# A change to a kernel

A Trainium2 kernel in raw Bass. Each change is traced through the code before it is run; then its result is given, and at the end why.

## The inputs

From the reference program:

~~~python
D_MODEL = 1024
BATCH = 1
SEQ = 512
DEPTH = 2
DEC_BATCH = 1
DEC_SEQ = 512
PAST_LEN = 128
GRID_W = 64
EPS = 1e-6
MLA_HEADS = 8
QK_NOPE = 64
QK_ROPE = 32
V_DIM = 64
Q_LORA = 256
KV_LORA = 256
ROPE_THETA = 10000.0
ATTN_BLOCK = 128
MLA_WIDTH = MLA_HEADS * V_DIM
NA_HEADS = 8
NA_DIM = 64
NA_WIN_H = 8
NA_WIN_W = 16
NA_WIDTH = NA_HEADS * NA_DIM
MIX0_WIDTH = MLA_WIDTH + NA_WIDTH
IN0_SIZES = (Q_LORA, KV_LORA, QK_ROPE, NA_WIDTH, NA_WIDTH, NA_WIDTH, MIX0_WIDTH)
IN0_WIDTH = sum(IN0_SIZES)
ML_HEADS = 4
ML_INNER = 2 * D_MODEL
ML_DIM = ML_INNER // ML_HEADS
ML_CONV = 5
QKV_BLOCK = 4
QKV_NB = ML_INNER // QKV_BLOCK
ML_CHUNK = 128
N_EVEN = (DEPTH + 1) // 2
N_ODD = DEPTH // 2
kernel_name = 'hybrid_mla_natten_mlstm_encoder'
~~~

The reference program's inputs, by name, type and shape:

~~~text
x_prompt: float32 [1, 512, 1024]
x_sample: float32 [1, 512, 1024]
c_prompt: float32 [1, 1024]
c_sample: float32 [1, 1024]
g_norm: float32 [2, 1024]
w_ada: float32 [2, 1024, 3072]
b_ada: float32 [2, 3072]
g_final: float32 [1024]
w_in0: float32 [1, 1024, 3104]
g_qlat: float32 [1, 256]
g_kvlat: float32 [1, 256]
w_uq: float32 [1, 256, 768]
w_ukv: float32 [1, 256, 1024]
na_rpb: float32 [1, 8, 15, 31]
w_out0: float32 [1, 1024, 1024]
w_in1: float32 [1, 1024, 4096]
conv_w: float32 [1, 5, 2048]
conv_b: float32 [1, 2048]
w_q: float32 [1, 512, 4, 4]
w_k: float32 [1, 512, 4, 4]
w_v: float32 [1, 512, 4, 4]
w_gate: float32 [1, 6144, 16]
b_gate: float32 [1, 16]
g_mh: float32 [1, 2048]
skip: float32 [1, 2048]
w_out1: float32 [1, 2048, 1024]
~~~

## The kernel

This version passes the check below. Parts that the changes do not touch are left out, as marked.

~~~python
from collections import namedtuple
import concourse.bass as bass
from concourse import mybir
F32 = mybir.dt.float32
F32R = mybir.dt.float32r
ALU = mybir.AluOpType
ACT = mybir.ActivationFunctionType
AX = mybir.AxisListType
P = 128
D = 1024
T = 512
G = 2
DC = D // P
TM = T // P
EPS = 1e-6
LAT = 256
HEADS = 8
NOPE, ROPE, VD = 64, 32, 64
QK = NOPE + ROPE
NA_D = 64
GRID_W = 64
ROWS = T // GRID_W
WIN_W = 16
# ... lines 24 to 26 left out
HC = IC // ML_H
ML_D = INNER // ML_H
# ... lines 29 to 42 stand in the diff
CONST_EARLY = CONST["perm"][0]
FOLD_QKV, FOLD_GATE, FOLD_BIF, FOLD_W = 0, 3 * 64, 3 * 64 + 3 * 16 * 16, 3 * 64 + 3 * 16 * 16 + 2
B_LAT, B_NAQK, B_NAV, B_KR = 0, 4, 12, 16
# ... lines 46 to 48 left out
SLOTS = 3
# ... lines 50 to 62 stand in the diff
                           " dve_h act_h n_square n_gpsimd n_tensor n_rstd fin_tensor fin_rstd fin_scale fin_out")
# ... lines 64 to 66 left out
def trunk(nc, xs, rows_in, fold_in, w_ada, blocks_in, up_q, up_kv, rpb_pad, const_in, out):
    a_rows = nc.dram_tensor("a_rows", (2 * ML_H, T), F32, kind="Internal").ap()
# ... lines 69 to 75 stand in the diff
            sems[name] = nc.alloc_semaphore(name)
        return sems[name]
# ... lines 78 to 80 left out
    def take(n, at=None):
        lo = free[0] if at is None else at
        if at is None:
            free[0] += (n + 7) // 8 * 8
        assert lo + n <= 53200, (lo, n)
        return nc.alloc_sbuf_tensor_at(f"at_{lo}_{n}", [P, n], F32, offset=arena_at + 4 * lo)[:, :]
    def chunks(ap, w):
        return ap.rearrange("p (c w) -> p c w", w=w)
    def take_r(name, n, at=None):
        lo = free[0] if at is None else at
# ... lines 91 to 95 left out
    def cst(name, rows=P):
        a, b = CONST[name]
        return const[0:rows, a:b]
    ident = cst("ident")
# ... lines 100 to 121 left out
    LAYER = free[0]
# ... lines 123 to 135 left out
    W0 = LAYER
    N0 = W0 + 12 * T
# ... lines 138 to 147 left out
    assert free[0] <= N0
    uq_r = (chunks(take_r("uq_hi", 2 * 768, at=xT_lo), 768), chunks(take_r("uq_lo", 2 * 768, at=at_uq), 768))
    ukv_r = (chunks(take_r("ukv_hi", 2 * 1024, at=xT_lo + 2 * 768), 1024), chunks(take_r("ukv_lo", 2 * 1024, at=at_ukv), 1024))
    lat_r = (chunks(take_r("lat_hi", 4 * T, at=V0 + 4 * T), T), chunks(take_r("lat_lo", 4 * T, at=at_lat), T))
# ... lines 152 to 160 stand in the diff
    sq = chunks(take(2 * T, at=W0 + 4 * T), T)
    naq = pair("naq", N0, N0 + 4 * T, n=4)
    nak = pair("nak", N0 + 8 * T, N0 + 12 * T, n=4)
    def by_token(at):
# ... lines 165 to 171 stand in the diff
    t1 = chunks(take(3 * T, at=N0 + 16 * T), T)
    qpe = chunks(take(2 * T, at=htmp_lo), T)
    navT = chunks(take(2 * T, at=htmp_lo), T)
    lsq = chunks(take(4 * T, at=N0 + 20 * T), T)
    ada_q = [take(2 * T, at=V0 + n * T) for n in (2, 9)]
    ada_rows = take(T, at=acc_lo)
    nsq = chunks(take(2 * T, at=N0 + 22 * T), T)
# ... lines 179 to 184 left out
    nmx = take(64)
    rsum = take(64)
    rinv = take(64)
# ... lines 188 to 221 left out
    def ps(n):
        return PS[n // 2][:, n % 2 * T:n % 2 * T + T]
# ... lines 224 to 233 left out
    TURN_BANK = (5, 6, 6)
# ... lines 235 to 237 left out
    def ada_part(p, k, q, n):
        col = 2 * DC * p + 4 * q
# ... lines 240 to 263 left out
    def ada_add(dve, p):
        dve.wait_ge(sem("ada_T"), p + 1)
        lo = VA["bada"][0] + 2 * DC * p
        o = mod.rearrange("p l c g -> p (l c) g")[:, 2 * DC * p:2 * DC * (p + 1)].rearrange("p (q n) g -> p q n g", q=4)
        src = ps(TURN_BANK[p]).rearrange("p (n q r) -> p q n r", n=4, q=4)[:, :, :, 0:G]
        bias = vecA[:, lo:lo + 2 * DC].rearrange("p (q n) -> p q n", q=4).unsqueeze(3).to_broadcast([P, 4, 4, G])
# ... lines 270 to 354 left out
    def p_vector(dve):
# ... lines 356 to 361 left out
        def expand(c):
            for w in range(3):
                a = Araw[:, w, c, :].unsqueeze(1).to_broadcast([P, 32, 4])
                dve.tensor_tensor(X[:, w, c, :].rearrange("p (n i) -> p n i", i=4), a, blk, ALU.mult).then_inc(sem("p_X"), 1)
# ... lines 366 to 382 left out
        ada_add(dve, 0)
# ... lines 384 to 389 stand in the diff
        def wait_split(pe, b):
            pe.wait_ge(sem("w_lo"), at("w_lo", b + 1))
        def act_split(act, b):
# ... lines 393 to 399 left out
            act.activation(whi[:, n % PAIRS, :, cols], wring[:, n % SLOTS, :, cols], ACT.Copy).then_inc(sem("w_hi"), 1)
        def dve_split(dve, b):
# ... lines 402 to 405 left out
            if b == B_KR:
                dve.tensor_tensor(whi[:, n % PAIRS, :, ROPE:2 * ROPE], wring[:, n % SLOTS, :, 0:ROPE],
                                  whi[:, n % PAIRS, :, 0:ROPE].bitcast(F32), ALU.subtract).then_inc(sem("w_lo"), 1)
# ... lines 409 to 426 left out
                pool.wait_ge(sem("sq_done"), at("sq_done", DC * (n - 1) + c + 1))
                if c == 0:
                    pool.tensor_copy(acc, sqb[:, 0]).then_inc(sem("sq_added"), 1)
                else:
                    pool.wait_ge(sem("sq_added"), at("sq_added", (DC - 1) * (n - 1) + c))
                    pool.tensor_tensor(acc, acc, sqb[:, c % 2], ALU.add).then_inc(sem("sq_added"), 1)
        def pe_mean_square(pe, n, bank, sqb):
            pe.wait_ge(sem("sq_added"), at("sq_added", (DC - 1) * n))
            pe.matmul(ps(bank), cst("ones"), acc, start=True, stop=False)
            pe.wait_ge(sem("sq_done"), at("sq_done", DC * n))
            pe.matmul(ps(bank), cst("ones"), sqb[:, (DC - 1) % 2], start=False, stop=True).then_inc(sem("ms_full"), 1)
        def dve_h(dve, n, l, h, src, splits={}, which=range(DC + 1)):
# ... lines 439 to 451 left out
        def act_h(act, n, l, h, which=range(DC)):
# ... lines 453 to 503 left out
            pe.wait_ge(sem("sq_added"), at("sq_added", (DC - 1) * 2))
            pe.matmul(ps(bank), cst("ones"), acc, start=True, stop=False)
            pe.wait_ge(sem("sq_done"), at("sq_done", DC * 2))
            pe.matmul(ps(bank), cst("ones"), sq1[:, (DC - 1) % 2], start=False, stop=True).then_inc(sem("ms_full"), 1)
        def fin_rstd(act, bank):
            act.preload_act_table(ACT.Ln)
            act.wait_ge(sem("ms_full"), at("ms_full", 2))
            act.activation(y_rstd, ps(bank), ACT.Ln, bias=cst("eps"), scale=1.0 / D).then_inc(sem("fin_ms"), 1)
            act.wait_ge(sem("fin_ms"), at("fin_ms", 1))
            act.activation(y_rstd, y_rstd, ACT.Exp, scale=-0.5).then_inc(sem("fin_rs"), 1)
        def fin_scale(dve, j):
            dve.wait_ge(sem("fin_rs"), at("fin_rs", 1))
            dve.wait_ge(sem("x_gfin"), at("x_gfin", j + 1))
            dve.tensor_tensor(xT[:, j], xT[:, j], y_rstd, ALU.mult).then_inc(sem("fin_y"), 1)
# ... lines 518 to 521 left out
        def a_sync(sp):
            def latent_weights():
                sp.dma_start(uq, up_q).then_inc(sem("up_in"), 16)
                sp.dma_start(ukv, up_kv).then_inc(sem("up_in"), 16)
# ... lines 526 to 540 stand in the diff
                        sp.wait_ge(sem("p_fold"), IC)
                    else:
                        sp.wait_ge(sem("blk_done"), B_END * g + 1)
                    latent_weights()
                if g == 0 and 5 <= b < 5 + 2 * (HEADS + 1) and b % 2:
# ... lines 546 to 555 left out
            if g == 0:
                sp.wait_ge(sem("t2_out"), at("t2_out", 16 * HEADS))
            for n in range(2):
                sp.wait_ge(sem(f"sg_out{n}"), at(f"sg_out{n}", 16 * (DC // 2)))
            stream_weights(sp, B_OUT0)
        def a_gpsimd(pool):
# ... lines 562 to 572 stand in the diff
                    pe.wait_ge(sem("rstd_done"), at("rstd_done", 1))
                pe.wait_ge(sem("a_dve" if c % 2 else "a_act"), at("a_dve" if c % 2 else "a_act", 2 + c // 2 + 1))
                if c >= 2:
                    pe.wait_ge(sem("nav_out"), at("nav_out", c - 1))
                for m in range(TM):
                    last = pe.transpose(ps(7 if c % 2 else 4)[:, m * P:(m + 1) * P],
                                        navT[:, c % 2, m * P:(m + 1) * P], ident)
                last.then_inc(sem("nav_full"), 1)
            def bank_free(b):
                if b < B_NAQK:
                    pe.wait_ge(sem("a_dve" if b % 2 else "a_act"), at("a_dve" if b % 2 else "a_act", b // 2 + 1))
                elif b < B_NAV:
                    pe.wait_ge(sem("naqk_lo"), at("naqk_lo", b - B_NAQK + 1))
                elif b < B_KR:
                    pe.wait_ge(sem("a_dve" if b % 2 else "a_act"), at("a_dve" if b % 2 else "a_act", 2 + (b - B_NAV) // 2 + 1))
# ... lines 588 to 629 left out
        def a_vector(dve):
            for b in range(B_OUT0):
                if b < B_NAQK and b % 2:
                    dve.wait_ge(sem("blk_done"), at("blk_done", b + 1))
                    dve.tensor_copy(lat[:, b], ps(b % 4)).then_inc(sem("a_dve"), 1)
                if b == B_NAV + 3:
                    for n, rs in enumerate((lrs[:, 0], lrs[:, 1])):
                        dve.wait_ge(sem("lat_rstd"), at("lat_rstd", n + 1))
                        for c in range(2):
                            dve.scalar_tensor_tensor(lat[:, 2 * n + c], lat[:, 2 * n + c],
                                                     va("gkv" if n else "gq", c), rs, ALU.mult, ALU.mult)\
# ... lines 641 to 654 stand in the diff
                dve_split(dve, b + PAIRS)
                if B_GATE + 1 <= b < B_GATE + 5:
                    for e in range(2):
                        n = b - B_GATE - 1 + 4 * e
                        dve.wait_ge(sem("up_hi"), at("up_hi", 2 * (b - B_GATE - 1) + e + 1))
                        dve.tensor_tensor(up_pieces[n][2], up_pieces[n][0], up_pieces[n][1].bitcast(F32), ALU.subtract)\
                            .then_inc(sem("up_lo"), 1)
# ... lines 662 to 672 left out
        def a_scalar(act):
# ... lines 674 to 677 left out
            for b in range(B_OUT0):
                if b == 3 and g:
                    groups[g - 1].fin_rstd(act, FIN_BANK)
                if b == B_NAQK + 2:
                    for c in range(4):
                        act.wait_ge(sem("a_dve" if c % 2 else "a_act"), at("a_dve" if c % 2 else "a_act", c // 2 + 1))
                        act.activation(lsq[:, c], lat[:, c], ACT.Square).then_inc(sem("lat_sq"), 1)
                if b == B_NAV:
# ... lines 686 to 689 left out
                    for n in range(2):
                        act.wait_ge(sem("lat_ln"), at("lat_ln", n + 1))
                        act.activation(lrs[:, n], lnl[:, n], ACT.Exp, scale=-0.5).then_inc(sem("lat_rstd"), 1)
                if b < B_NAQK and b % 2 == 0:
                    act.wait_ge(sem("blk_done"), at("blk_done", b + 1))
                    act.activation(lat[:, b], ps(b % 4), ACT.Copy).then_inc(sem("a_act"), 1)
                if B_NAQK <= b < B_NAV:
# ... lines 697 to 708 stand in the diff
                if b >= B_GATE:
# ... lines 710 to 728 left out
                        act.activation(up_pieces[n][1], up_pieces[n][0], ACT.Copy).then_inc(sem("up_hi"), 1)
        QS = QK ** -0.5
        J_KR, J_QPE, J_QN, J_QR, J_KN, J_END = 0, 1, 3, 7, 9, 13
        def b_bank(n):
            return ps((n + 4) % 8 if n < 8 else n - 8)
        def b_scalar(act):
# ... lines 735 to 743 left out
            for h in range(4, HEADS):
                lo = 32 * (h % 4)
# ... lines 746 to 753 left out
        def b_vector(dve):
            if g == 0:
                dve.wait_ge(sem("const_in"), 16)
                dve.wait_ge(sem("t2_out"), 16 * HEADS)
# ... lines 758 to 760 left out
            dve.tensor_tensor(t0[0:ROPE, 2], b_bank(J_KR)[ROPE:2 * ROPE], cst("cos")[ROPE:2 * ROPE], ALU.mult).then_inc(sem("b_kt"), 1)
            dve.tensor_tensor(t1[0:ROPE, 2], b_bank(J_KR)[0:ROPE], cst("sin", ROPE), ALU.mult).then_inc(sem("b_t1"), 1)
# ... lines 763 to 765 left out
            for k in range(2):
                dve.wait_ge(sem("b_full"), at("b_full", J_QR + k + 1))
                dve.tensor_tensor(t1[:, k], b_bank(J_QR + k), cst("sin"), ALU.mult).then_inc(sem("b_t1"), 1)
# ... lines 769 to 772 left out
                else:
                    for h in range(4):
                        lo = 32 * h
# ... lines 776 to 786 left out
                pool.tensor_tensor(t0[:, k], qpe[:, k], cst("cos"), ALU.mult).then_inc(sem("b_t0"), 1)
# ... lines 788 to 791 left out
        def b_tensor(pe):
            pe.wait_ge(sem("up_lo"), at("up_lo", 8))
            if g == 0:
                pe.wait_ge(sem("const_in"), 16)
            for n in range(J_END):
# ... lines 797 to 809 left out
                elif J_QR <= n < J_KN:
                    pe.wait_ge(sem("b_act"), at("b_act", n - J_QR + 1))
                    last = pe.matmul(o, cst("perm"), qpe[:, n - J_QR], start=True, stop=True)
                else:
                    w, lo, c = (uq_r, 512 + (n - J_QPE) * P, 0) if n < J_QN else (uq_r, (n - J_QN) * P, 0) if n < J_QR \
                        else (ukv_r, (n - J_KN) * P, 2)
                    for k in range(2):
# ... lines 817 to 836 stand in the diff
                sp.dma_start(sg0[:, c % 2], sg_kept[c]).then_inc(sem(f"sg_in{c % 2}"), 16)
            sp.wait_ge(sem("b_rs"), at("b_rs", 1))
            for c in range(2):
# ... lines 840 to 854 stand in the diff
                    pe.wait_ge(sem("b_v"), at("b_v", m - 1))
                tok = slice(m * P, (m + 1) * P)
# ... lines 857 to 860 left out
            def score_pair(j):
                u, half = attention_pair(j)
                if j == 0:
                    pe.wait_ge(sem("b_qr"), at("b_qr", 4))
                    pe.wait_ge(sem("b_kpes"), at("b_kpes", HEADS - 1))
                    pe.wait_ge(sem("b_act"), at("b_act", 2 + HEADS))
# ... lines 867 to 874 left out
                if j >= 2:
                    pe.wait_ge(sem("c_exp"), at("c_exp", j - 1))
# ... lines 877 to 880 left out
                last.then_inc(sem("c_s"), 1)
            def score_quad(j):
                u, half = attention_pair(j)
                n = (u - HEADS) // 2
                if j == MLA_END:
# ... lines 886 to 900 stand in the diff
                    if j == 0:
                        pe.wait_ge(sem("b_kn_act"), at("b_kn_act", 4))
                    if j >= 1:
                        pe.wait_ge(sem("c_pd" if q else "c_pa"), at("c_pd" if q else "c_pa", j))
# ... lines 905 to 911 stand in the diff
                n = u // 2
                if j == 1:
# ... lines 914 to 928 stand in the diff
                if i < MLA_END:
                    score_pair(i)
                    if i < TM:
                        latent_values(i)
                elif i < HALVES and i % 2 == 0:
# ... lines 934 to 947 left out
        def c_vector(dve):
            def lo_o(c):
# ... lines 950 to 962 stand in the diff
                    if u < HEADS:
                        dve.tensor_reduce(nmx[:, 2 * i:2 * i + 2], ps2(i % 2).rearrange("p (e t) -> p e t", e=2), AX.X,
# ... lines 965 to 984 stand in the diff
                    if j >= 4:
                        dve.wait_ge(sem("c_pv"), at("c_pv", j - 3))
# ... lines 987 to 994 stand in the diff
                    act.wait_ge(sem("b_vf"), at("b_vf", i + 1))
                    act.activation(vmla[:, i], ps(V_BANK[i]).rearrange("p (h d) -> p h d", d=VD), ACT.Copy).then_inc(sem("b_v"), 1)
                if LT <= i < HALVES + LT:
                    j = i - LT
                    act.wait_ge(sem("c_t"), at("c_t", 2 * j + 1))
                    if j >= 4:
                        act.wait_ge(sem("c_pv"), at("c_pv", j - 3))
                    act.activation(PT[j % 4][:, 0:T], ps(4), ACT.Copy).then_inc(sem("c_pa"), 1)
                if i < HALVES:
                    u = attention_pair(i)[0]
                    act.wait_ge(sem("c_max"), at("c_max", i + 1))
                    if i == 3:
# ... lines 1007 to 1029 stand in the diff
            b = B_OUT0 + j
            if k == 0:
                wait_split(pe, b)
                if j == 0:
                    pe.wait_ge(sem("c_max"), at("c_max", HALVES))
                if j >= 4:
                    pe.wait_ge(sem("x_upd"), at("x_upd", j - 3))
            if j < 2:
                pe.wait_ge(sem("d_o"), at("d_o", k + 1))
# ... lines 1039 to 1082 left out
                    act.wait_ge(sem("sq_added"), at("sq_added", j - 1))
                act.activation(sq[:, j % 2], xT[:, j], ACT.Square).then_inc(sem("sq_done"), 1)
# ... lines 1085 to 1089 left out
        E_BANK, GATE_BANK = 4, 7
# ... lines 1091 to 1095 left out
                    pe.wait_ge(sem("e_conv"), at("e_conv", TAPS * (c - 2)))
# ... lines 1097 to 1136 left out
            act.wait_ge(sem("e_conv"), at("e_conv", TAPS * (c + 1)))
            act.activation(xc[:, c], yconv[:, c % 2], ACT.Silu, bias=va("convb", c)).then_inc(sem("e_xc"), 1)
        def dve_up(dve):
# ... lines 1140 to 1147 left out
            for c in range(IC):
                src, y = up_bank(c), yconv[:, c % 2]
# ... lines 1150 to 1152 left out
                    dve.wait_ge(sem("e_xc"), at("e_xc", c - 1))
                dve.tensor_scalar(y, src, vb("convw", 2 * IC + c), None, ALU.mult).then_inc(sem("e_conv"), 1)
                for n, t in enumerate((0, 1, 3, 4)):
                    d = t - 2
                    lo, hi = max(0, -d), T - max(0, d)
                    dve.wait_ge(sem("e_conv"), at("e_conv", TAPS * c + n + 1))
                    dve.scalar_tensor_tensor(y[:, lo:hi], src[:, lo + d:hi + d], vb("convw", t * IC + c),
                                             y[:, lo:hi], ALU.mult, ALU.add).then_inc(sem("e_conv"), 1)
# ... lines 1161 to 1163 left out
            pe.wait_ge(sem("e_xc"), at("e_xc", c0 + 2))
# ... lines 1165 to 1174 left out
            pe.matmul(ps(GATE_BANK)[0:40], cst("sel"), gate_part, start=True, stop=True).then_inc(sem("f_pe"), 1)
# ... lines 1176 to 1193 left out
                        sp.wait_ge(sem("u_z"), at("u_z", n - 1))
# ... lines 1195 to 1230 left out
        def e_gpsimd(pool):
            def split_x(h, c):
                n = h * HC + c
                pool.wait_ge(sem("e_xc"), at("e_xc", n + 1))
# ... lines 1235 to 1240 left out
            def masked(h):
# ... lines 1242 to 1244 left out
                for d in range(2):
                    mask = cst("dmf" if d else "dmb").unsqueeze(1).to_broadcast([P, TM, P])
# ... lines 1247 to 1262 left out
                    pool.tensor_tensor(xc[:, n], xc[:, n], sz[:, n % 2], ALU.mult).then_inc(sem("u_z"), 1)
# ... lines 1264 to 1295 left out
                    pe.wait_ge(sem("e_conv"), at("e_conv", TAPS * (IC + c - 4)))
# ... lines 1297 to 1309 left out
                    pe.wait_ge(sem("e_xc"), at("e_xc", n + 1))
# ... lines 1311 to 1384 left out
                    pe.wait_ge(sem("u_lo"), at("u_lo", c + 1))
# ... lines 1386 to 1427 left out
        def e_scalar(act):
# ... lines 1429 to 1463 left out
                    act.wait_ge(sem("u_z"), at("u_z", n + 1))
                    act.activation(u_H[0][:, n], xc[:, n], ACT.Copy).then_inc(sem("u_hi"), 1)
# ... lines 1466 to 1524 left out
            for b in range(B_TAIL + 1, B_END):
# ... lines 1526 to 1539 left out
                j, half = out1_block(b)
# ... lines 1541 to 1543 left out
                        act.wait_ge(sem("sq_added"), at("sq_added", (DC - 1) + j - 1))
                    act.activation(sq1[:, j % 2], xT[:, j], ACT.Square).then_inc(sem("sq_done"), 1)
                    act.wait_ge(sem("sq_done"), at("sq_done", DC + j + 1))
                    act.activation(xT[:, j], xT[:, j], ACT.Copy, scale=va("gfin", j)).then_inc(sem("x_gfin"), 1)
        def e_vector(dve):
# ... lines 1549 to 1580 left out
            def gate_columns():
                dve.wait_ge(sem("f_pe"), at("f_pe", 3))
                src = ps(GATE_BANK)[:, 0:64].rearrange("p (m k r) -> p m k r", m=4, k=2)
# ... lines 1584 to 1595 left out
            def weights(h, i):
# ... lines 1597 to 1600 left out
                for d in range(2):
                    lo, hi = reach(d, i)
# ... lines 1603 to 1613 left out
                lo, hi = i * P, (i + 1) * P
# ... lines 1615 to 1620 left out
            def stats(h, m):
                dve.wait_ge(sem("g_num"), at("g_num", 4 * h + m + 1))
                link(dve.bn_stats(bnst[:, 6 * m:6 * m + 6], ps(4 + m)))
                if h > 0:
                    dve.wait_ge(sem("g_rs"), at("g_rs", 4 * (h - 1) + m + 1))
                dve.bn_aggr(mv[:, m], bnst[:, 6 * m:6 * m + 6]).then_inc(sem("g_mv"), 1)
# ... lines 1627 to 1629 left out
                    dve.wait_ge(sem("u_hi"), at("u_hi", n + 1))
                    dve.tensor_tensor(u_H[1][:, n], xc[:, n], u_H[0][:, n].bitcast(F32), ALU.subtract)\
                        .then_inc(sem("u_lo"), 1)
# ... lines 1633 to 1699 left out
            for b in range(B_TAIL + 2, B_END):
# ... lines 1701 to 1706 left out
                j, half = out1_block(b)
# ... lines 1708 to 1752 left out
def constants():
    import numpy as np
    c = np.zeros((P, CONST_W), np.float32)
    def put(name, v, rows=P):
        a, b = CONST[name]
        c[0:rows, a:b] = v
    put("ident", np.eye(P))
    perm = np.zeros((P, P))
# ... lines 1761 to 1765 left out
    put("krsum", np.concatenate([np.tile(perm[0:ROPE, 0:ROPE], (2, 1)), np.tile(np.eye(ROPE), (2, 1))], axis=1), 2 * ROPE)
    put("ones", 1.0)
    inv = (np.float32(1.0) / (np.float32(10000.0) ** (np.arange(0, ROPE, 2, dtype=np.float32) / np.float32(ROPE)))).astype(np.float32)
    ang = (np.arange(T, dtype=np.float32)[:, None] * inv[None, :]).astype(np.float32)
    put("cos", np.tile(np.cos(ang).T, (8, 1)))
    put("sin", np.tile(np.sin(ang).T, (8, 1)))
# ... lines 1772 to 1780 stand in the diff
    put("eps", EPS)
    put("one", 1.0)
    put("mhalf", -0.5)
    sel = np.zeros((P, 40), np.float32)
# ... lines 1785 to 1791 left out
def vectors(a):
    import numpy as np
    rows = np.zeros((2 * P, P), np.float32)
    def put(at, v):
        v = v.reshape(-1, P)
        rows[at:at + len(v)] = v
    put(0, a["c_prompt"])
    put(8, a["c_sample"])
    for tile, name, key in ((VA, "gn", "g_norm"), (VA, "bada", "b_ada"), (VA, "gfin", "g_final"), (VA, "gq", "g_qlat"),
                            (VA, "gkv", "g_kvlat"), (VA, "convb", "conv_b"), (VB, "convw", "conv_w"), (VB, "gmh", "g_mh"),
                            (VB, "skip", "skip")):
        put((P if tile is VB else 0) + tile[name][0], a[key])
    return rows
def blocks(w_in0, w_out0, w_in1, w_out1):
# ... lines 1806 to 1809 left out
    for b in range(B_END):
# ... lines 1811 to 1826 left out
        else:
            j, half = out1_block(b)
# ... lines 1829 to 1835 left out
def folded(a):
    import numpy as np
    c = np.zeros((P, FOLD_W), np.float32)
    for w, key in enumerate(("w_q", "w_k", "w_v")):
        c[:, FOLD_QKV + 64 * w:FOLD_QKV + 64 * (w + 1)] = a[key][0].reshape(IC, P, 4).transpose(1, 0, 2).reshape(P, 64)
    c[:, FOLD_GATE:FOLD_BIF] = a["w_gate"][0].reshape(3 * IC, P, 16).transpose(1, 0, 2).reshape(P, 3 * IC * 16)
    c[0:8, FOLD_BIF:FOLD_W] = a["b_gate"][0].reshape(2, 2, 4).transpose(0, 2, 1).reshape(8, 2)
# ... lines 1843 to 1851 stand in the diff
    import concourse.bacc as bacc
    from concourse.bass_utils import run_bass_kernel_spmd
    a = {k: np.asarray(v) for k, v in inputs.items()}
    arrays = {
        "xs": np.stack([a[k][0].T.reshape(DC, P, T).transpose(1, 0, 2) for k in ("x_prompt", "x_sample")]),
# ... lines 1857 to 1869 left out
~~~

## The check

Each version is built for the chip and then run in the instruction-level simulator with its race detector on. The run must end, and the outputs must be finite and agree with the reference within bounds. A version can fail by a data race, a semaphore race, a deadlock, NaN or inf, wrong values, a read of memory that it has not written, or a refusal by the build. The simulator fills memory that was never written with NaN and refuses most reads of bytes that still belong to an earlier tile.

## Change 1, to the kernel above

~~~diff
--- before.py
+++ after.py
@@ -29,14 +29,14 @@
 TAPS = 5
 NEG = -1e30
 RPB_R, RPB_C = 15, 31
-PADW = 128
-BANDS = 14
+HALF_W = GRID_W // 8
+BLK_W = GRID_W // TM
 VA = dict(c=(0, 16), gn=(16, 32), bada=(32, 80), gfin=(80, 88), gq=(88, 90), gkv=(90, 92), convb=(92, 108))
 VB = dict(convw=(0, 80), gmh=(80, 96), skip=(96, 112))
 CONST = {}
 _at = 0
 for _n, _w in (("ident", P), ("blk", 32), ("ones", P), ("mf", 1), ("mb", 1), ("eps", 1), ("one", 1), ("mhalf", 1), ("pad", 3),
-               ("perm", P), ("cos", T), ("sin", T), ("dmf", P), ("dmb", P), ("band", GRID_W), ("sel", 40), ("krsum", 2 * ROPE)):
+               ("perm", P), ("cos", T), ("sin", T), ("dmf", P), ("dmb", P), ("band", 2 * BLK_W), ("edge", 2), ("sel", 40), ("krsum", 2 * ROPE)):
     CONST[_n] = (_at, _at + _w)
     _at += _w
 CONST_W = _at
@@ -50,13 +50,13 @@
 PAIRS = 2
 PER_GROUP = dict(
     a_act=4, a_dve=4, b_act=10, b_full=13, b_kn=4, b_kn_act=4, b_kpe=1, b_kpes=7, b_qr=4, b_qr_act=4, b_rs=1, b_kt=1, b_t0=2, b_t1=3, b_v=4, b_vf=4, blk_done=81,
-    c_exp=32, c_max=32, c_nrm=32, c_pa=32, c_pd=32, c_pv=32, c_ri=32, c_s=32, c_t=64, d_hi=8, d_o=8, d_tmp=8, e_conv=80, e_xc=16,
+    c_exp=24, c_max=24, c_nrm=24, c_pa=24, c_pd=24, c_pv=24, c_ri=24, c_s=24, c_t=48, d_hi=8, d_o=8, d_tmp=8, e_conv=80, e_xc=16,
     e_xm=16, f_colc=2, f_dve=9, f_pe=3, f_row=4, f_sc=4, fin_ms=1, fin_rs=1, fin_y=8, g_Am=8, g_D=56, g_P=32, g_Pn=16,
     g_ab=128, g_ar=16, g_dve=80, g_fac=32, g_hn=16, g_kf=16, g_kh=16, g_kk=16, g_mv=16, g_num=16, g_ph=16, g_pt=16, g_rs=16,
     g_s=16, g_skx=16, g_t=16, g_tr=16, g_u=16, g_v=16, g_vf=16, g_vh=16, g_xh=16, g_xs=16, h_hi=16, h_lo=16, h_scaled=16,
     kr_done=1, lat_ln=2, lat_ms=2, lat_ready=4, lat_rstd=2, lat_sq=4, ln_done=1, ms_full=2, naqk_hi=8, naqk_lo=8, nav_full=4, nav_out=4,
     nx_add=7, nx_ln=1, nx_ms=1, nx_sq=8, rstd_done=2, sg_done=8, sg_in0=64, sg_in1=64, sg_out0=64, sg_out1=64, shl=2,
-    sq_added=14, sq_done=16, t2_band=8, t2_in0=64, t2_in1=64, t2_out=128, t2_raw0=128, t2_raw1=128, up_hi=8, up_lo=8, u_hi=16, u_lo=16, u_z=16,
+    sq_added=14, sq_done=16, t2_band=8, t2_in0=48, t2_in1=48, t2_in2=32, t2_out=128, t2_raw0=64, t2_raw1=64, up_hi=8, up_lo=8, u_hi=16, u_lo=16, u_z=16,
     up_in=32, w_lo=81, x_back=16, x_gfin=8, x_out=16, x_upd=16, y_hi=8, y_lo=8, z_bias=1, z_in0=128, z_in1=128, z_norm=2,
     z_out0=128, z_out1=128, z_sg=16)
 Group = namedtuple("Group", "a_sync a_gpsimd a_tensor a_scalar a_vector e_sync e_gpsimd e_tensor e_scalar e_vector act_split dve_split stream_weights"
@@ -69,7 +69,7 @@
     z_kept = nc.dram_tensor("z_kept", (IC, P, T), F32, kind="Internal").ap()
     sg_kept = nc.dram_tensor("sg_kept", (DC, P, T), F32, kind="Internal").ap()
     x_kept = nc.dram_tensor("x_kept", (P, DC * T), F32, kind="Internal").ap()
-    t2_masked = nc.dram_tensor("t2_masked", (HEADS, P, BANDS * GRID_W), F32, kind="Internal").ap()
+    t2_masked = nc.dram_tensor("t2_masked", (HEADS, P, T), F32, kind="Internal").ap()
     sems = {}
     def sem(name):
         if name not in sems:
@@ -152,9 +152,8 @@
     up_pieces = [(w[:, k], w_r[0][:, k], w_r[1][:, k]) for w, w_r in ((uq, uq_r), (ukv, ukv_r)) for k in range(2)]
     up_pieces += [(lat[:, c], lat_r[0][:, c], lat_r[1][:, c]) for c in range(4)]
     Pt = take(8 * T, at=W0).rearrange("p (s u t) -> p s u t", s=4, t=T)
-    T2 = chunks(take(2 * 896, at=W0 + 8 * T), 896)
+    T2 = chunks(take(3 * T, at=W0 + 8 * T), T)
     PT = [take(2 * T, at=at) for at in (V0 + 4 * T, V0 + 6 * T, N0 + 16 * T, N0 + 18 * T)]
-    assert W0 + 8 * T + 2 * 896 <= N0
     sg_new = chunks(take(2 * T, at=V0), T)
     sg0 = chunks(take(2 * T, at=htmp_lo), T)
     otmp = [take(T, at=rstd_lo), take(T, at=acc_lo)]
@@ -165,7 +164,8 @@
         return take(4 * T, at=at).rearrange("p (m h d) -> p m h d", m=TM, h=HEADS)
     nav = by_token(N0 + 20 * T)
     vmla = by_token(V0)
-    T2raw = chunks(take(2 * 896, at=N0 + 16 * T), 896)
+    T2raw = chunks(take(T, at=N0 + 16 * T), T // 2)
+    T2new = chunks(take(2 * T, at=N0 + 17 * T), T)
     qcat = chunks(take(8 * T, at=Q0), T)
     kcat = chunks(take(8 * T, at=K0), T)
     t0 = chunks(take(3 * T, at=V0), T)
@@ -384,6 +384,32 @@
         dve.wait_ge(sem("mod_set"), 3)
         dve.wait_ge(sem("rstd_done"), 1)
         groups[0].dve_h(dve, 0, 0, h_A, xT, splits={1: 0, 2: 1})
+    def by_col(ap):
+        return ap.rearrange("p (r c) -> p r c", c=GRID_W)
+    def query_cols(ap, i):
+        if i == TM - 1:
+            return by_col(ap).rearrange("p r (u c) -> p r u c", c=HALF_W)[:, :, 0:8:7]
+        return by_col(ap)[:, :, BLK_W * i + HALF_W:BLK_W * (i + 1) + HALF_W]
+    def key_cols(ap, i):
+        v = by_col(ap).rearrange("p r (v c) -> p v r c", c=BLK_W)
+        return v[:, 0:TM:TM - 1] if i == TM - 1 else v[:, i:i + 2]
+    def by_block(ap):
+        return ap.rearrange("p (v r c) -> p r v c", v=TM, c=BLK_W)
+    def in_blocks(ap):
+        return by_col(ap).rearrange("p r (v c) -> p r v c", c=BLK_W)
+    def query_sources(ap):
+        return by_col(ap)[:, :, HALF_W:GRID_W - HALF_W].rearrange("p r (i c) -> p r i c", c=BLK_W), query_cols(ap, TM - 1)
+    def query_parts(ap):
+        return ap[:, 0:T - P].rearrange("p (i r c) -> p r i c", r=ROWS, c=BLK_W), \
+            ap[:, T - P:T].rearrange("p (r u c) -> p r u c", r=ROWS, c=HALF_W)
+    def source_pieces(ap):
+        x = by_col(ap)
+        return [x[:, :, BLK_W * i + HALF_W:BLK_W * (i + 1) + HALF_W] for i in range(TM - 1)] + [x[:, :, 0:HALF_W], x[:, :, GRID_W - HALF_W:GRID_W]]
+    def query_pieces(ap):
+        x = [ap[:, i * P:(i + 1) * P].rearrange("p (r c) -> p r c", c=BLK_W) for i in range(TM)]
+        return x[:TM - 1] + [x[TM - 1][:, :, 0:HALF_W], x[TM - 1][:, :, HALF_W:BLK_W]]
+    def stats(j):
+        return slice(2 * j, 2 * j + 2) if j < 2 * HEADS else slice(4 * j - 4 * HEADS, 4 * j - 4 * HEADS + 4)
     def group(g):
         def at(name, n):
             return PER_GROUP[name] * g + n
@@ -526,15 +552,13 @@
             def bias_tables(h):
                 if h < HEADS:
                     if h >= 2:
-                        sp.wait_ge(sem("t2_out"), at("t2_out", 16 * (h - 1)))
-                    for rr in range(2):
-                        src = bass.AP(tensor=rpb_pad.tensor, offset=h * RPB_R * PADW + (1 - rr) * PADW,
-                                      ap=[[1, GRID_W], [PADW, BANDS], [1, GRID_W]])
-                        sp.dma_start(T2raw[64 * rr:64 * rr + 64, h % 2].rearrange("p (e k) -> p e k", k=GRID_W), src)\
-                            .then_inc(sem(f"t2_raw{h % 2}"), 16)
+                        sp.wait_ge(sem("t2_band"), at("t2_band", h - 1))
+                    src = bass.AP(tensor=rpb_pad.tensor, offset=h * BLK_W * RPB_R * 2 * BLK_W,
+                                  ap=[[2 * BLK_W, ROWS], [RPB_R * 2 * BLK_W, BLK_W], [1, T // 2]])
+                    sp.dma_start(T2raw[:, h % 2], src).then_inc(sem(f"t2_raw{h % 2}"), 16)
                 if h >= 1:
                     sp.wait_ge(sem("t2_band"), at("t2_band", h))
-                    sp.dma_start(t2_masked[h - 1], T2raw[:, (h - 1) % 2]).then_inc(sem("t2_out"), 16)
+                    sp.dma_start(t2_masked[h - 1], T2new[:, (h - 1) % 2]).then_inc(sem("t2_out"), 16)
             for b in range(B_OUT0):
                 if b == 1:
                     if g == 0:
@@ -562,11 +586,20 @@
             if g:
                 return
             pool.wait_ge(sem("const_in"), 16)
-            band = cst("band").unsqueeze(1).to_broadcast([P, BANDS, GRID_W])
+            parts = [P, 2, ROWS, BLK_W]
+            band = cst("band").rearrange("p (b c) -> p b c", b=2).unsqueeze(2).to_broadcast(parts)
+            edge = cst("edge").unsqueeze(2).unsqueeze(3).to_broadcast(parts)
             for h in range(HEADS):
-                pool.wait_ge(sem(f"t2_raw{h % 2}"), at(f"t2_raw{h % 2}", 32 * (h // 2 + 1)))
-                t = T2raw[:, h % 2].rearrange("p (e k) -> p e k", k=GRID_W)
-                pool.tensor_tensor(t, t, band, ALU.add).then_inc(sem("t2_band"), 1)
+                pool.wait_ge(sem(f"t2_raw{h % 2}"), at(f"t2_raw{h % 2}", 16 * (h // 2 + 1)))
+                if h:
+                    pool.wait_ge(sem("t2_out"), at("t2_out", 16 * h))
+                t = T2raw[:, h % 2, ::-1].rearrange("p (k w) -> p k w", w=2 * BLK_W)
+                near = t.rearrange("p k (b c) -> p b k c", b=2)
+                wrap = t[:, :, HALF_W:HALF_W + BLK_W].unsqueeze(1).to_broadcast(parts)
+                for o, v, mask in ((0, near, band), (T // 2, wrap, edge)):
+                    new = T2new[:, h % 2, o:o + T // 2].rearrange("p (b k c) -> p b k c", b=2, c=BLK_W)
+                    last = pool.tensor_tensor(new, v, mask, ALU.add)
+                last.then_inc(sem("t2_band"), 1)
         def a_tensor(pe):
             def token_major(c):
                 if c == 0:
@@ -641,14 +674,15 @@
                                 .then_inc(sem("lat_ready"), 1)
                 if B_NAV <= b < B_KR and b % 2:
                     dve.wait_ge(sem("blk_done"), at("blk_done", b + 1))
-                    dve.tensor_copy(navT[:, (b - B_NAV) % 2], ps(b % 4)).then_inc(sem("a_dve"), 1)
+                    dve.tensor_copy(by_block(navT[:, (b - B_NAV) % 2]), in_blocks(ps(b % 4))).then_inc(sem("a_dve"), 1)
                 if B_NAQK <= b < B_NAV:
                     n = b - B_NAQK
                     dve.wait_ge(sem("naqk_hi"), at("naqk_hi", n + 1))
                     o = (naq if n < 4 else nak)
                     if n < 4:
-                        dve.scalar_tensor_tensor(naq[1][:, n], ps(b % 4), NA_D ** -0.5, naq[0][:, n].bitcast(F32),
-                                                 ALU.mult, ALU.subtract).then_inc(sem("naqk_lo"), 1)
+                        for lo, hi, scores in zip(query_pieces(naq[1][:, n]), query_pieces(naq[0][:, n].bitcast(F32)), source_pieces(ps(b % 4))):
+                            last = dve.scalar_tensor_tensor(lo, scores, NA_D ** -0.5, hi, ALU.mult, ALU.subtract)
+                        last.then_inc(sem("naqk_lo"), 1)
                     else:
                         dve.tensor_tensor(nak[1][:, n - 4], ps(b % 4), nak[0][:, n - 4].bitcast(F32), ALU.subtract)\
                             .then_inc(sem("naqk_lo"), 1)
@@ -697,12 +731,14 @@
                     n = b - B_NAQK
                     act.wait_ge(sem("blk_done"), at("blk_done", b + 1))
                     if n < 4:
-                        act.activation(naq[0][:, n], ps(b % 4), ACT.Copy, scale=NA_D ** -0.5).then_inc(sem("naqk_hi"), 1)
+                        for hi, scores in zip(query_parts(naq[0][:, n]), query_sources(ps(b % 4))):
+                            last = act.activation(hi, scores, ACT.Copy, scale=NA_D ** -0.5)
+                        last.then_inc(sem("naqk_hi"), 1)
                     else:
                         act.activation(nak[0][:, n - 4], ps(b % 4), ACT.Copy).then_inc(sem("naqk_hi"), 1)
                 if B_NAV <= b < B_KR and b % 2 == 0:
                     act.wait_ge(sem("blk_done"), at("blk_done", b + 1))
-                    act.activation(navT[:, (b - B_NAV) % 2], ps(b % 4), ACT.Copy).then_inc(sem("a_act"), 1)
+                    act.activation(by_block(navT[:, (b - B_NAV) % 2]), in_blocks(ps(b % 4)), ACT.Copy).then_inc(sem("a_act"), 1)
                 if b == B_KR:
                     act.wait_ge(sem("blk_done"), at("blk_done", b + 1))
                     act.activation(kr[0:2 * ROPE], ps(b % 4)[0:2 * ROPE], ACT.Copy).then_inc(sem("kr_done"), 1)
@@ -817,20 +853,23 @@
                         last = three(pe, o, (w[0][:, k, lo:lo + P], w[1][:, k, lo:lo + P]), (lat_r[0][:, c + k], lat_r[1][:, c + k]),
                                      k == 0, k == 1)
                 last.then_inc(sem("b_full"), 1)
-        HALVES = 2 * HEADS * 2
+        HALVES = 2 * HEADS + HEADS
         def attention_pair(j):
+            if j >= MLA_END:
+                return HEADS + j - MLA_END, 0
             quad, e = divmod(j, 2)
             return 2 * (quad // 2) + e, quad % 2
         LT, LV, LO = 3, 4, 5
-        MLA_END = HALVES // 2
+        MLA_END = 2 * HEADS
+        GATED = (8, 12, 16, 20, 22, 24, 26, 28)
         def s_bank(j):
             return 2 * (j % 2)
         V_BANK = (6, 7, 6, 7)
         def c_sync(sp):
             def bias(h):
-                if h >= 2:
-                    sp.wait_ge(sem("c_max"), at("c_max", MLA_END + 4 * ((h - 2) // 2) + 2 + h % 2 + 1))
-                sp.dma_start(T2[:, h % 2], t2_masked[h]).then_inc(sem(f"t2_in{h % 2}"), 16)
+                if h >= 3:
+                    sp.wait_ge(sem("c_max"), at("c_max", MLA_END + h - 2))
+                sp.dma_start(T2[:, h % 3], t2_masked[h]).then_inc(sem(f"t2_in{h % 3}"), 16)
             def gate(c):
                 if c >= 2:
                     sp.wait_ge(sem("d_tmp"), at("d_tmp", c - 1))
@@ -840,15 +879,17 @@
                 gate(c)
             sp.wait_ge(sem("b_full"), at("b_full", J_END))
             sp.wait_ge(sem("b_v"), at("b_v", TM))
-            for h in range(2):
+            for h in range(3):
                 bias(h)
             sp.dma_start(xT, xs[g]).then_inc(sem("xT_in"), 16)
             for c in range(2, 5):
                 gate(c)
-            for h in range(2, HEADS):
+            for h in range(3, 7):
                 bias(h)
-                if h % 2:
-                    gate(5 + (h - 3) // 2)
+            gate(5)
+            bias(7)
+            gate(6)
+            gate(7)
         def c_tensor(pe):
             def latent_values(m):
                 if m >= 2:
@@ -886,15 +927,16 @@
                     pe.wait_ge(sem("c_exp"), at("c_exp", j))
                 else:
                     pe.wait_ge(sem("c_max"), at("c_max", j))
-                for m in range(2):
-                    col = (2 * half + m) * P
+                for m in range(TM):
                     for s, (a, b) in enumerate(((0, 0), (0, 1), (1, 0))):
                         for e in range(2):
                             r = 64 * e
-                            last = pe.matmul(ps(s_bank(j + e) + m), naq[a][r:r + 64, n, col:col + P], nak[b][r:r + 64, n],
-                                             start=(s == 0), stop=(s == 2))
-                            if m == 1 and s == 2:
+                            o = ps(s_bank(j + e) + m // 2)[:, 2 * P * (m % 2):2 * P * (m % 2 + 1)]
+                            last = pe.matmul(o.rearrange("p (b r c) -> p b r c", b=2, c=BLK_W), naq[a][r:r + 64, n, m * P:(m + 1) * P],
+                                             key_cols(nak[b][r:r + 64, n], m), start=(s == 0), stop=(s == 2))
+                            if m == TM - 1 and s == 2:
                                 last.then_inc(sem("c_s"), 1)
+            NEAR = ((3, 0), (0, 0)), ((1, 1), (2, 0)), ((0, 1), (1, 0)), ((2, 1), (3, 1))
             def turn(j):
                 pe.wait_ge(sem("c_nrm"), at("c_nrm", j + 1))
                 for q in range(2):
@@ -905,7 +947,8 @@
                     for s in (2 * q, 2 * q + 1):
                         for e in range(2):
                             col = 2 * P * (s % 2) + P * e
-                            last = pe.transpose(ps(4 + q)[:, col:col + P], Pt[:, j % 4, e, s * P:(s + 1) * P], ident)
+                            m, k = (e, s) if j < MLA_END else (NEAR[s][e][0] // 2, 2 * (NEAR[s][e][0] % 2) + NEAR[s][e][1])
+                            last = pe.transpose(ps(4 + q)[:, col:col + P], Pt[:, j % 4, m, k * P:(k + 1) * P], ident)
                     last.then_inc(sem("c_t"), 1)
             def values_of_two(j):
                 u, half = attention_pair(j)
@@ -914,15 +957,33 @@
                     pe.wait_ge(sem("b_v"), at("b_v", TM))
                 if half == 0 and n >= 2:
                     pe.wait_ge(sem("d_tmp"), at("d_tmp", n - 1))
-                v = vmla if u < HEADS else nav
                 pe.wait_ge(sem("c_pa"), at("c_pa", j + 1))
+                if u >= HEADS:
+                    near_values(j, n)
+                    return
                 for s in range(TM):
                     if s == 2:
                         pe.wait_ge(sem("c_pd"), at("c_pd", j + 1))
                     for e in range(2):
                         last = pe.matmul(ps(6 + n % 2)[64 * e:64 * e + 64, 2 * P * half:2 * P * half + 2 * P],
-                                         v[:, s, (2 * n + e) % HEADS], PT[(j - 1 + e) % 4][:, 2 * P * s:2 * P * s + 2 * P],
+                                         vmla[:, s, 2 * n + e], PT[(j - 1 + e) % 4][:, 2 * P * s:2 * P * s + 2 * P],
                                          start=(s == 0), stop=(s == TM - 1))
+                        if s == TM - 1:
+                            last.then_inc(sem("c_pv"), 1)
+            def near_values(j, n):
+                for s, v in enumerate((0, 2, 1, 3)):
+                    if s == 2:
+                        pe.wait_ge(sem("c_pd"), at("c_pd", j + 1))
+                    for e in range(2):
+                        o = ps(6 + n % 2)[64 * e:64 * e + 64]
+                        w = nav[:, v, (2 * n + e) % HEADS]
+                        if v % 3:
+                            parts = [(by_col(o)[:, :, BLK_W * v - HALF_W:BLK_W * v + 3 * HALF_W].rearrange("p r (i c) -> p i r c", c=BLK_W), 0, 2)]
+                        else:
+                            parts = [(query_cols(o, NEAR[s][k][0]), k, k + 1) for k in range(2)]
+                        for q, lo, hi in parts:
+                            last = pe.matmul(q, w, PT[(j - 1 + e) % 4][:, 2 * P * s + P * lo:2 * P * s + P * hi],
+                                             start=(s == 0 and lo == 0), stop=(s == TM - 1 and lo == 1))
                         if s == TM - 1:
                             last.then_inc(sem("c_pv"), 1)
             for i in range(HALVES + LV):
@@ -950,13 +1011,13 @@
                 dve.wait_ge(sem("d_hi"), at("d_hi", c + 1))
                 dve.tensor_tensor(o_D[1][:, c], otmp[c % 2], o_D[0][:, c].bitcast(F32), ALU.subtract).then_inc(sem("d_o"), 1)
             for i in range(HALVES + 7):
-                if i >= 8 and i % 4 == 0:
-                    c = i // 4 - 2
-                    dve.wait_ge(sem("c_pv"), at("c_pv", 4 * c + 4))
+                if i in GATED:
+                    c = GATED.index(i)
+                    dve.wait_ge(sem("c_pv"), at("c_pv", i - LV))
                     dve.wait_ge(sem(f"sg_in{c % 2}"), at(f"sg_in{c % 2}", 16 * (c // 2 + 1)))
                     dve.tensor_tensor(otmp[c % 2], ps(6 + c % 2), sg0[:, c % 2], ALU.mult).then_inc(sem("d_tmp"), 1)
-                if i >= 10 and i % 4 == 2:
-                    lo_o(i // 4 - 2)
+                if i - 2 in GATED:
+                    lo_o(GATED.index(i - 2))
                 if i < HALVES:
                     u, half = attention_pair(i)
                     dve.wait_ge(sem("c_s"), at("c_s", i + 1))
@@ -965,20 +1026,19 @@
                                           ALU.max, negate=True).then_inc(sem("c_max"), 1)
                     else:
                         h = u - HEADS
-                        if half == 0:
-                            dve.wait_ge(sem(f"t2_in{h % 2}"), at(f"t2_in{h % 2}", 16 * (h // 2 + 1)))
+                        dve.wait_ge(sem(f"t2_in{h % 3}"), at(f"t2_in{h % 3}", 16 * (h // 3 + 1)))
                         dve.wait_ge(sem("c_t"), at("c_t", 2 * (i - 3)))
-                        for e in range(2):
-                            col = 6 - 2 * (2 * half + e)
-                            bias = T2[:, h % 2].rearrange("p (e k) -> p e k", k=GRID_W)[:, col:col + ROWS, ::-1]
-                            last = dve.tensor_tensor_reduce(chunks(Pt[:, i % 4, e], GRID_W),
-                                                            chunks(ps(s_bank(i) + e), GRID_W), bias, -1.0, 3.0e38,
-                                                            ALU.add, ALU.min, nmx[:, 2 * i + e:2 * i + e + 1])
+                        for m in range(TM):
+                            lo, wrap = 2 * P * (m % 2), 2 * P * (m // (TM - 1))
+                            n = stats(i).start + m
+                            last = dve.tensor_tensor_reduce(Pt[:, i % 4, m // 2, lo:lo + 2 * P], ps(s_bank(i) + m // 2)[:, lo:lo + 2 * P],
+                                                            T2[:, h % 3, wrap:wrap + 2 * P], -1.0, 3.0e38,
+                                                            ALU.add, ALU.min, nmx[:, n:n + 1])
                         last.then_inc(sem("c_max"), 1)
                 if 1 <= i < HALVES + 1:
                     j = i - 1
                     dve.wait_ge(sem("c_exp"), at("c_exp", j + 1))
-                    dve.reciprocal(rinv[:, 2 * j:2 * j + 2], rsum[:, 2 * j:2 * j + 2]).then_inc(sem("c_ri"), 1)
+                    dve.reciprocal(rinv[:, stats(j)], rsum[:, stats(j)]).then_inc(sem("c_ri"), 1)
                 if LT <= i < HALVES + LT:
                     j = i - LT
                     dve.wait_ge(sem("c_t"), at("c_t", 2 * j + 2))
@@ -987,8 +1047,8 @@
                     dve.tensor_copy(PT[j % 4][:, T:2 * T], ps(5)).then_inc(sem("c_pd"), 1)
         def c_scalar(act):
             for i in range(HALVES + LO + 1):
-                if i >= 9 and i % 4 == 1:
-                    c = i // 4 - 2
+                if i - 1 in GATED:
+                    c = GATED.index(i - 1)
                     act.wait_ge(sem("d_tmp"), at("d_tmp", c + 1))
                     act.activation(o_D[0][:, c], otmp[c % 2], ACT.Copy).then_inc(sem("d_hi"), 1)
                 if i < TM:
@@ -1007,23 +1067,23 @@
                         act.wait_ge(sem("b_vf"), at("b_vf", TM))
                     if i >= 4:
                         act.wait_ge(sem("c_t"), at("c_t", 2 * (i - 3)))
-                    for e in range(2):
-                        n = 2 * i + e
+                    for m, n in enumerate(range(stats(i).start, stats(i).stop)):
                         if u < HEADS:
-                            last = act.activation(Pt[:, i % 4, e], ps(s_bank(i) + e), ACT.Exp, bias=nmx[:, n:n + 1],
+                            last = act.activation(Pt[:, i % 4, m], ps(s_bank(i) + m), ACT.Exp, bias=nmx[:, n:n + 1],
                                                   accum_out=rsum[:, n:n + 1])
                         else:
-                            last = act.activation(Pt[:, i % 4, e], Pt[:, i % 4, e], ACT.Exp, bias=nmx[:, n:n + 1],
-                                                  scale=-1.0, accum_out=rsum[:, n:n + 1])
+                            near = Pt[:, i % 4, m // 2, 2 * P * (m % 2):2 * P * (m % 2 + 1)]
+                            last = act.activation(near, near, ACT.Exp, bias=nmx[:, n:n + 1], scale=-1.0, accum_out=rsum[:, n:n + 1])
                     last.then_inc(sem("c_exp"), 1)
         def c_gpsimd(pool):
             for j in range(HALVES):
                 if j == 0:
                     pool.wait_ge(sem("b_kpes"), at("b_kpes", HEADS - 1))
                 pool.wait_ge(sem("c_ri"), at("c_ri", j + 1))
-                for e in range(2):
-                    n = 2 * j + e
-                    last = pool.tensor_scalar(Pt[:, j % 4, e], Pt[:, j % 4, e], rinv[:, n:n + 1], 1.0, ALU.mult, ALU.mult)
+                w = T if j < MLA_END else T // 2
+                for m, n in enumerate(range(stats(j).start, stats(j).stop)):
+                    p = chunks(Pt[:, j % 4].rearrange("p u t -> p (u t)"), w)[:, m]
+                    last = pool.tensor_scalar(p, p, rinv[:, n:n + 1], 1.0, ALU.mult, ALU.mult)
                 last.then_inc(sem("c_nrm"), 1)
         MS_BANK, Z_BANK = 7, 0
         def out0(pe, j, k):
@@ -1772,9 +1832,9 @@
     s, t = np.arange(P)[:, None], np.arange(P)[None, :]
     put("dmf", np.where(t < s, -NEG, 0.0))
     put("dmb", np.where(t > s, -NEG, 0.0))
-    col, key = np.arange(P)[:, None] % GRID_W, np.arange(GRID_W)[None, ::-1]
-    lo = np.clip(col - WIN_W // 2, 0, GRID_W - WIN_W)
-    put("band", np.where((key >= lo) & (key < lo + WIN_W), 0.0, NEG))
+    col, key = np.arange(P)[:, None] % BLK_W, np.arange(2 * BLK_W)[None, :]
+    put("band", np.where((key >= col) & (key < col + WIN_W), 0.0, NEG))
+    put("edge", np.where(col // HALF_W == np.arange(2)[None, :], 0.0, NEG))
     put("blk", (np.arange(P)[:, None] // 4 == np.arange(32)[None, :]).astype(np.float32))
     put("mf", (np.arange(P)[:, None] < 4).astype(np.float32))
     put("mb", (np.arange(P)[:, None] >= 4).astype(np.float32))
@@ -1843,9 +1903,11 @@
     return c
 def padded(rpb):
     import numpy as np
-    c = np.zeros((HEADS * RPB_R, PADW), np.float32)
-    lo = GRID_W - WIN_W
-    c[:, lo:lo + RPB_C] = rpb.reshape(HEADS * RPB_R, RPB_C)[:, ::-1]
+    c = np.zeros((HEADS, BLK_W, RPB_R, 2 * BLK_W), np.float32)
+    flipped = np.zeros((HEADS, RPB_R, 3 * BLK_W), np.float32)
+    flipped[:, :, HALF_W:HALF_W + RPB_C] = rpb.reshape(HEADS, RPB_R, RPB_C)[:, ::-1, ::-1]
+    for k in range(BLK_W):
+        c[:, k] = flipped[:, :, k:k + 2 * BLK_W]
     return c
 def kernel(**inputs):
     import numpy as np
~~~

### Trace

**1. Hunks in diff order.**
- Constants: `BANDS` and `PADW` go. `HALF_W` = 8, `BLK_W` = 16. `band` narrows from 64 to 32 and `edge` (2) is new.
- `PER_GROUP`: `c_*` 24, `c_t` 48, `t2_in0/1/2` 48/48/32, `t2_raw` 64.
- `t2_masked` becomes (8, 128, 512). T2 has three slots of T; T2raw has two of T/2; T2new is new.
- Column-block helpers and `stats` are added.
- `bias_tables` and the gpsimd band loop are rewritten.
- navT, naq hi and naq lo are written permuted by column block.
- `HALVES` = 24. `GATED`, the `c_sync` order, `score_quad`, `turn`, `near_values`, `c_vector`, `c_scalar` and `c_gpsimd` change.
- `constants()` and `padded()` follow.

**2. Bias values.** Partition p = (r, k) receives 256 words from offset r·32 + k·480. The last word is 7·32+255 = 479, inside its 480-word plane. Word (a, b) is `flipped[r+a, k+b]`. After `::-1`, key row kr = 7−a and w = 31−b, giving rpb row 14−(r+7−kr) = kr−r+7 and column 30−(k+31−w−8) = w−k+7. Block i has query column 16i+8+k and key column 16i+w, so the difference plus 15 is w−k+7: equal. The band `key >= col, key < col+16` is query−8 to query+7, the window for columns 8 to 55. For block 3 (columns 0–7 and 56–63), `wrap` sets w = 8+c, giving 15+c−k; query k against key c, or 48+k against 48+c, needs the same. `edge` admits only the matching end. k+b reaches 46, below 48.

**3. Bias pipeline.** Could a T2raw or T2new slot be overwritten early?
- Raw h waits `t2_band` h−1, so pool has finished head h−2, the last reader of that slot.
- Pool head h waits `t2_raw` 16(h//2+1) and `t2_out` 16h. The out DMA of h−1 is issued in `bias_tables(h)` after raw h and after `t2_band` h, which pool has already given.
- h=0 waits on no `t2_out`. h=1 waits for 16, from out 0. h=7 waits for 112.

There is no cycle, and one out DMA is in flight at a time. `last.then_inc` covers both pool writes, since each core takes its share in order. T2new ends at N0+19T, below lsq at N0+20T. `b_vector` waits `t2_out` 128 before the t1 writes that overlap it.

**4. Operand shapes.** Pool operands have three free dimensions, as `o` in `ada_add` does. The lo pass is cut into five pieces of two free dimensions: blocks 0–2 and the two halves of block 3, paired with 3+2 source pieces. The hi pass zips [8,3,16] with [8,3,16] and [8,2,8] with [8,2,8].

The raw DMA pairs `T2raw[:, h % 2]` [128,256] with a source of [8,16,256], and `near_values` gives a [64,2,8,16] output for a flat 256-column moving operand. Element counts agree. Whether the builder compares shapes beyond counts is not printed and the Trainium skill does not say, so this stays a residual risk.

**5. Space.** T2 ends at W0+11T, below N0 = W0+12T. `stats(23)` is 60 to 64, exactly the 64 columns of nmx, rsum and rinv; `stats(15)` ends at 32, where `stats(16)` begins. The local `stats(h, m)` lives inside `e_vector` and does not shadow the uses in the c functions.

**6. Scores.** Query block m is contiguous in the permuted naq. `key_cols` gives blocks m, m+1, or 0 and 3 through `0:4:3`. The output order (b, r, c) equals T2new's `(b k c)`. For j=16, e=0 uses banks 0/1 and e=1 banks 2/3. m=0 and m=1 share a bank, and each starts with `start`. By the Trainium skill's PSUM page that clears the bank's bits, but m=0 has done all three passes before m=1 begins, so only bits and no sums are lost. The two row tiles stay in different banks. Each head's `c_s` comes at m=3, s=2, after its other writes. j=16 waits `c_exp` 16; j=18 waits `c_max` 18, which frees all four banks.

**7. Turn and near values.** Block b sits at u = b//2, offset 256(b%2), with its key half next. `turn` uses k = 2(b%2)+half: the same place. The transposes put NEAR[s][e] at column 256·(s%2)+128e of bank 4 or 5.
- s=0, v=0: (block 3, half 0) and (block 0, half 0), both key block 0.
- s=1, v=2: blocks 1 and 2, columns 24–55.
- s=2, v=1: blocks 0 and 1, columns 8–39.
- s=3, v=3: block 2 half 1, block 3 half 1.

Every query block receives two key blocks, the right ones. `by_block(navT)` puts key block v at v·128 in (r, c) order, so `nav[:, v]` matches.

Does the single `start` lose data? At s=0, lo=0 it clears the bank on the quadrants of e. Block 0, then blocks 1 and 2, find clear bits and overwrite; later visits add. The e=1 start clears only quadrants 2 and 3. All 512 columns are written before DVE reads. The sum is whole.

**8. Statistics.** DVE writes four negated slices and minima to nmx. ACT applies `scale=-1.0` with that bias, pool scales each 256-slice by its own rinv, and m=3 takes wrap offset 256. Masked terms near −1e30 give exp 0, and every row has 128 live keys, so no division by zero follows.

**9. Schedule.** `GATED` waits `c_pv` 4, 8, 12, 16, 18, 20, 22, 24; each odd j yields two increments, and c=4 needs j=17, hence 18.
- At DVE trip 22, the values of j=17 need `c_pa` and `c_pd` 18, given at trip 20 by ACT and DVE. They also need `d_tmp` 3, from trip 16.
- n=7 needs `d_tmp` 6, from DVE trip 24, whose wait is `c_pv` 20.
- Last: gate at trip 28, hi at 29 (the ACT loop ends at 29), lo at 30 (the DVE loop ends at 30).

otmp c=5 is rewritten at trip 28 by c=7; `lo_o(5)` ran at 26 after `d_hi`. The PE loop's own call lines are left out.

**10. Sync order.** bias(3) waits `c_max` 17, the last read of slot 0 by head 0. gate(4) before it needs `d_tmp` 3, trip 16, earlier than head 3's read at trip 19. bias(6) needs `c_max` 20; gate(5) needs `d_tmp` 4, at trip 20; bias(7) needs `c_max` 21, and its reader is trip 23. gate(6) needs `d_tmp` 5 from trip 22 and serves 26; gate(7) needs 6 from trip 24 and serves 28. No wait looks ahead. Counts per slot are 3, 3 and 2 DMAs, matching 48, 48 and 32.

**11. Weighing.** No race, cycle or wrong index was found. The riskiest new access is the partial-column accumulation in `near_values`, closed by `start=(s == 0 and lo == 0)` with clear-bit overwrite. The remaining doubt is a builder shape check on the mismatched views, or something in the left-out loop lines. The forecast is a pass.

Verdict before the run: it passes the check (chance of passing: 77 in 100).

### Result

The version passed the check. It also gave the right result on a Trainium2 chip.

## Why change 1 passed

A near version failed with a semaphore race:

~~~text
SemaphoreRace: Pool (I-904) waits for semaphore $124 t2_out >= 16, which can be met by SP (I-225) (incremented it to 16) and also by SP (I-236) (incremented it to 32): on hardware the wait may pass after either.
~~~

From that version to this one:

~~~diff
--- before.py
+++ after.py
@@ -592,6 +592,6 @@
             for h in range(HEADS):
                 pool.wait_ge(sem(f"t2_raw{h % 2}"), at(f"t2_raw{h % 2}", 16 * (h // 2 + 1)))
-                if h >= 2:
-                    pool.wait_ge(sem("t2_out"), at("t2_out", 16 * (h - 1)))
+                if h:
+                    pool.wait_ge(sem("t2_out"), at("t2_out", 16 * h))
                 t = T2raw[:, h % 2, ::-1].rearrange("p (k w) -> p k w", w=2 * BLK_W)
                 near = t.rearrange("p k (b c) -> p b k c", b=2)
@@ -983,5 +983,6 @@
                             parts = [(query_cols(o, NEAR[s][k][0]), k, k + 1) for k in range(2)]
                         for q, lo, hi in parts:
-                            last = pe.matmul(q, w, PT[(j - 1 + e) % 4][:, 2 * P * s + P * lo:2 * P * s + P * hi], start=(s < 2), stop=(s >= 2))
+                            last = pe.matmul(q, w, PT[(j - 1 + e) % 4][:, 2 * P * s + P * lo:2 * P * s + P * hi],
+                                             start=(s == 0 and lo == 0), stop=(s == TM - 1 and lo == 1))
                         if s == TM - 1:
                             last.then_inc(sem("c_pv"), 1)
~~~

The delicate place is `t2_out`, one counter for all eight `t2_masked` stores, which also guards the two `T2new` slots. Now `if h:` with `at("t2_out", 16 * h)` makes Pool wait for stores 0 to h−1 before it writes head h. Store h leaves only after `t2_band` h+1, which Pool gives after that wait. So store h cannot start before store h−1 has landed, and each threshold has one source.

The near version waited only from `h >= 2`, for `16 * (h - 1)`. Head 1 had no wait, so store 1 needed only `t2_band` 2 and could be in flight beside store 0. Pool's wait for 16 at h=2 could then be met by either: the message names I-225 (16) and I-236 (32), likely stores 0 and 1. Pool would then overwrite `T2new` slot 0 for head 2 while store 0 may still read it.

The second hunk, the `start` and `stop` flags in `near_values`, has no part in this message. Read from the code alone, `start=(s < 2)` would clear the bank's written bits again at s=1, so the visits at s=2 and s=3 would overwrite blocks 0 and 3 instead of adding to them; no run shown tests that fault by itself.

The rule is in the message and in the Trainium skill's DMA page: two DMAs in flight on one semaphore fill each other's count, because engines finish independently. The near version on a chip: not run. The passing version also gave the right result on a chip.

The trace in hindsight. The forecast was right. Step 3 decided it: it ran h=0, 1 and 7 (no wait, 16, 112) and concluded "one out DMA is in flight at a time", which is exactly what the near version lacked. Step 7's check of the single `start` covers the other hunk. Recounted and correct: the 479 last word in step 2, `stats(23)` 60 to 64, the `GATED` waits 4, 8, 12, 16, 18, 20, 22, 24, and the slot counts 48, 48, 32. Step 4's open doubt about mismatched view shapes was a guess at the builder, and the pass settles it: these shapes were accepted. Step 9 left the PE loop's calls unseen, since those lines are left out; the pass settles that no deadlock came from them in this run.

To carry over. When several DMAs increment one semaphore and a wait counts only some of them, check that each DMA the wait does not count is ordered after that wait or after the increments it counts, here through Pool's `t2_out` wait and `t2_band`.
